# Forward pass of SwiGLU, differential attention, mLSTM and rotary attention layers

A Trainium2 kernel in Tile, and a series of changes to it. Each change is traced through the code, then its result is given.

`make_plan` lists the projection weights (all but the gate weights `gw`) as pieces of 1024 columns; `start` brings the first four and `load` the rest over `nc.sync` into the six `wraw` slots. `pump`, after `start` has done the first three, rounds each piece to a high part on ScalarE (`whi`) and subtracts to get the low part on VectorE (`wlo`). `products` runs twelve matmuls per piece into PSUM banks of tag "acc" and hands each finished chunk to an evacuation function. `step`, called once per piece, runs what `later` queued: first `pre`, then `pump`, then `post`. Tile supplies the semaphores and gives each tile its slot at its first write.

## The inputs

The reference program's inputs, by name, type and shape:

~~~text
x: float32 [1, 256, 1024]
positions: int32 [1, 256]
rel_bias: float32 [32, 4]
ffn1_norm: float32 [1, 1024]
ffn1_wg: float32 [1, 1024, 2816]
ffn1_wu: float32 [1, 1024, 2816]
ffn1_wd: float32 [1, 2816, 1024]
mix_norm: float32 [1, 1024]
w_in: float32 [1, 1024, 4096]
lambda_q1: float32 [1, 64]
lambda_k1: float32 [1, 64]
lambda_q2: float32 [1, 64]
lambda_k2: float32 [1, 64]
subln_g: float32 [1, 128]
w_fourier_out: float32 [1, 512, 1024]
w_attn_out: float32 [1, 512, 1024]
w_out: float32 [1, 1024, 1024]
ffn2_norm: float32 [1, 1024]
ffn2_wg: float32 [1, 1024, 2816]
ffn2_wu: float32 [1, 1024, 2816]
ffn2_wd: float32 [1, 2816, 1024]
final_norm: float32 [1024]
positions_2: int32 [1, 256]
norm_mix_2: float32 [2, 1024]
norm_ffn_2: float32 [2, 1024]
ffn_w_in_2: float32 [2, 1024, 5632]
ffn_w_out_2: float32 [2, 2816, 1024]
a_w_in_2: float32 [1, 1024, 3080]
a_b_gates_2: float32 [1, 8]
a_g_out_2: float32 [1, 4, 256]
a_w_out_2: float32 [1, 1024, 1024]
b_w_in_2: float32 [1, 1024, 3072]
b_g_q_2: float32 [1, 128]
b_g_k_2: float32 [1, 128]
b_w_out_2: float32 [1, 1024, 1024]
c_w_in_2: float32 [0, 1024, 6144]
c_g_out_2: float32 [0, 4, 512]
c_w_out_2: float32 [0, 2048, 1024]
d_w_in_2: float32 [0, 1024, 2048]
d_conv_w_2: float32 [0, 4, 1024]
d_conv_b_2: float32 [0, 1024]
d_w_gates_2: float32 [0, 4, 256, 512]
d_b_gates_2: float32 [0, 4, 512]
d_lru_2: float32 [0, 1024]
d_w_out_2: float32 [0, 1024, 1024]
~~~

## The kernel

This version passes the check below. Parts that the changes do not touch are left out, as marked.

~~~python
import math
from collections import deque
from contextlib import ExitStack
import numpy as np
import concourse.bacc as bacc
import concourse.bass as bass
import concourse.tile as tile
from concourse import mybir
from concourse.bass_utils import run_bass_kernel_spmd
F32 = mybir.dt.float32
F32R = mybir.dt.float32r
BF16 = mybir.dt.bfloat16
I32 = mybir.dt.int32
U8 = mybir.dt.uint8
AF = mybir.ActivationFunctionType
ALU = mybir.AluOpType
AX = mybir.AxisListType
PSUM = bass.MemoryType.PSUM
P = 128
S = 256
D = 1024
KB = D // P
FF = 2816
FB = FF // P
EPS = 1e-6
EPS_SUB = 1e-5
LAM_INIT = 0.8 - 0.6 * math.exp(-0.3 * 0)
BIG = 1.0e30
T5_LEAST = [1, 2, 3, 4, 5, 6, 7, 8, 12, 16, 23, 32, 46, 64, 91]
GAINS = ["ffn1_norm", "mix_norm", "ffn2_norm", "final_norm", "nm0", "nf0", "nm1", "nf1"]
C_GAIN = {n: i * KB for i, n in enumerate(GAINS)}
C_AG = 64
C_SUBG = 72
C_GQ = 73
C_GK = 74
C_REL = 76
C_LAM = 204
C_BG = 460
C_GQ32 = 468
C_GK32 = 500
C_INV = 532
C_FN = 564
NCST = C_FN + D
T_ID = 0
T_TRI = 128
T_ONE = 256
T_CMASK = 384
T_WMASK = 768
T_FC = 1024
T_DFT = 1280
T_SEL = 1796
NTAB = 2308
HS = S // 2 + 1
def tables():
# ... lines 55 to 68 left out
    f = np.outer(s, s[:HS]) % S * (2.0 * np.pi / S)
    sin = np.sin(f)
    sin[:, [0, HS - 1]] = 0.0
    t[:, T_DFT:T_DFT + 4 * HS] = np.stack([np.cos(f), sin], 1).reshape(2, P, 2 * HS).transpose(1, 0, 2).reshape(P, 4 * HS)
    for h in range(4):
        t[h, T_SEL + h * P:T_SEL + (h + 1) * P] = 1.0
    return t
class Net:
    def __init__(self, ctx, tc, a):
        self.tc, self.nc, self.a = tc, tc.nc, a
        pool = lambda name, bufs, **k: ctx.enter_context(tc.tile_pool(name=name, bufs=bufs, **k))
        self.cp = pool("consts", 1)
        self.wp = pool("wraw", 6)
        self.whp = pool("whi", 6)
        self.wlp = pool("wlo", 6)
        self.xp = pool("xres", 6)
        self.xsp = pool("xsplit", 8)
        self.hp = pool("hsplit", 26)
        self.tp = pool("tmp", 3)
        self.sp = pool("small", 3)
        self.ps = pool("psum", 8, space=PSUM)
        self.plan, self.pieces = [], []
        self.loaded = self.cast = self.done = 0
        self.jobs, self.credit = deque(), 0.0
        self.now, self.pre, self.post = 0, {}, {}
    def later(self, d, fn, post=False):
        (self.post if post else self.pre).setdefault(self.now + d, []).append(fn)
    def step(self, us):
        for fn in self.pre.pop(self.now, []):
            fn()
        self.pump()
        for fn in self.post.pop(self.now, []):
            fn()
        self.now += 1
        self.credit = self.credit + us if self.jobs else 0.0
        while self.jobs and self.credit >= self.jobs[0][0]:
            cost, job = self.jobs.popleft()
            self.credit -= cost
            job()
    def drain(self):
        while self.pre or self.post:
            for fn in self.pre.pop(self.now, []) + self.post.pop(self.now, []):
                fn()
            self.now += 1
    def flush_jobs(self):
        while self.jobs:
            self.jobs.popleft()[1]()
    AHEAD = 3
    def add_plan(self, name, order):
        for c, i in order:
            self.plan.append([name, self.a[name][c], i * 1024, 1024, None])
    @staticmethod
    def order(chunks, n, cross=0, width=2):
        chunks = list(chunks)
        head = sorted(((c, i) for c in chunks[:cross] for i in range(n)), key=lambda p: (p[1] // width, p[0], p[1]))
        return head + [(c, i) for c in chunks[cross:] for i in range(n)]
    def load(self, upto):
        while self.loaded < min(upto, len(self.plan)):
            name, src, o, m, _ = self.plan[self.loaded]
            raw = self.raw(self.loaded)
            self.nc.sync.dma_start(raw[:, :m], src[:, o:o + m])
            self.loaded += 1
    def raw(self, i):
        self.plan[i][4] = t = self.wp.tile([P, 1024], F32, name="wraw", tag="wraw")
        return t
    def pump(self):
        nc = self.nc
        self.load(self.done + self.AHEAD + 8)
        while self.cast < min(self.done + self.AHEAD + 1, len(self.plan)):
            name, src, o, m, raw = self.plan[self.cast]
            wh = self.whp.tile([P, 1024], F32R, name="whi", tag="whi")
            nc.scalar.activation(wh[:, :m], raw[:, :m], AF.Copy)
            self.pieces.append([name, wh, None, m])
            self.cast += 1
            if self.cast > 1:
                self.low(self.cast - 2)
        if self.cast == len(self.plan):
            self.low(self.cast - 1)
    def start(self):
        nc, a = self.nc, self.a
        raw = [self.raw(i) for i in range(4)]
        xt = [self.slot() for _ in range(KB // 2)]
        def part(q, i, c0=0, c1=1024):
            o = self.plan[i][2]
            q.dma_start(raw[i][:, c0:c1], self.plan[i][1][:, o + c0:o + c1])
        def load_xt(q, i):
            q.dma_start(xt[i].rearrange("p (b t) -> p b t", b=2), a["xt"][2 * i:2 * i + 2].rearrange("b p t -> p b t"))
        nc.scalar.dma_start(self.cst[:, :C_AG], a["cst"][:, :C_AG])
        load_xt(nc.sync, 0)
        part(nc.sync, 0, 0, 512)
        part(nc.sync, 0, 512)
        part(nc.sync, 1)
        part(nc.sync, 2)
        load_xt(nc.sync, 1)
        part(nc.sync, 3)
        load_xt(nc.sync, 2)
        load_xt(nc.sync, 3)
        nc.sync.dma_start(self.tbl[:, :T_CMASK], a["tbl"][:, :T_CMASK])
        for c in range(2):
            for tb in range(2):
                nc.sync.dma_start(self.x[c][tb], a["x"][tb * P:(tb + 1) * P, c * 512:(c + 1) * 512])
        self.loaded = 4
        xs = [self.xsp.tile([P, 2, S], F32R, name="xs", tag="xs") for _ in range(KB)]
        def split_x(n):
            g = self.gcol("ffn1_norm", n)
            src = xt[n // 2][:, (n % 2) * S:(n % 2 + 1) * S]
            self.split_hi(xs[n], src, g)
            return lambda: self.split_lo(xs[n], src, g)
        for i in range(3):
            w = [p.tile([P, 1024], F32R, name=t, tag=t) for p, t in ((self.whp, "whi"), (self.wlp, "wlo"))]
            self.pieces.append([self.plan[i][0], w[0], w[1], 1024])
            size = (512, 1024, 1024)[i]
            for o in range(0, 1024, size):
                lo = split_x(o // 512) if i == 0 else lambda: None
                c = slice(o, o + size)
                nc.scalar.activation(w[0][:, c], raw[i][:, c], AF.Copy)
                lo()
                nc.vector.tensor_sub(w[1][:, c], raw[i][:, c], w[0][:, c].bitcast(F32))
        self.cast = 3
        for n in range(2, KB):
            self.later(max(0, n // 2 - 2), lambda n=n: split_x(n)(), post=n > 3)
        return [(t[:, 0], t[:, 1]) for t in xs]
    def low(self, i):
        if self.pieces[i] and self.pieces[i][2] is None:
            name, src, o, m, raw = self.plan[i]
            wl = self.wlp.tile([P, 1024], F32R, name="wlo", tag="wlo")
            self.nc.vector.tensor_sub(wl[:, :m], raw[:, :m], self.pieces[i][1][:, :m].bitcast(F32))
            self.pieces[i][2] = wl
    def piece(self, name):
        while self.cast <= self.done + 1 and self.cast < len(self.plan):
            self.pump()
        self.low(self.done)
        nm, wh, wl, m = self.pieces[self.done]
        self.pieces[self.done] = None
        assert nm == name, (nm, name)
        self.done += 1
        return lambda o, k=P: (wh[:, o:o + k], wl[:, o:o + k])
    def bank(self):
        return self.ps.tile([P, 512], F32, name="acc", tag="acc")
    def aux(self):
        return self.bank()
    def tmp(self, tag, n=S, bufs=None):
        return self.tp.tile([P, n], F32, name=tag, tag=tag, **({"bufs": bufs} if bufs else {}))
    def tmp2(self, dt=F32):
        return self.tp.tile([P, 512], dt, name="t2", tag="t2", bufs=5)
    def col(self, name, n, bufs=None):
        return self.sp.tile([P, n], F32, name=name, tag=name, **({"bufs": bufs} if bufs else {}))
    def slot(self):
        return self.hp.tile([P, 512], F32, name="h", tag="h")
    def pair(self):
        return self.hp.tile([P, 2, S], F32R, name="h", tag="h")
    def splits(self):
        return [self.hp.tile([P, 512], F32R, name="h", tag="h") for _ in range(2)]
    def tab(self, c, n):
        return self.tbl[:, c:c + n]
    def gcol(self, name, k):
        c = C_GAIN[name] + k
        return self.cst[:, c:c + 1]
    def rsqrt(self, v, n, tag):
        nc = self.nc
        y = self.col(f"rsq{tag}", n)
        nc.gpsimd.tensor_tensor(y, v, self.mhalf[:, :n], ALU.pow)
        return y
    def split_hi(self, dst, src, gain=None):
        kw = {} if gain is None else {"scale": gain}
        self.nc.scalar.activation(dst[:, 0], src, AF.Copy, **kw)
    def split_lo(self, dst, src, gain=None):
        nc = self.nc
        if gain is None:
            nc.vector.tensor_sub(dst[:, 1], src, dst[:, 0].bitcast(F32))
        else:
            nc.vector.scalar_tensor_tensor(
                dst[:, 1], src, gain, dst[:, 0].bitcast(F32), ALU.mult, ALU.subtract)
    def turn_to(self, pt, src):
        for j in range(2):
            for tb in range(2):
                o = j * S + tb * P
                self.nc.tensor.transpose(pt[:, o:o + P], src[tb][:, j * P:(j + 1) * P], self.ident)
    def turned(self, src, scale=None, n=2):
        out = []
        for i in range(n):
            pt = self.aux()
            self.turn_to(pt, [s[:, i * S:(i + 1) * S] for s in src])
            t = self.slot()
            kw = {} if scale is None else {"scale": scale}
            self.nc.scalar.activation(t, pt, AF.Copy, **kw)
            out += [t[:, :S], t[:, S:]]
        return out
    def split_pair(self, pt):
        nc = self.nc
        hi, lo = self.splits()
        nc.scalar.activation(hi, pt, AF.Copy)
        nc.vector.tensor_sub(lo, pt, hi.bitcast(F32))
        return [(hi[:, j * S:(j + 1) * S], lo[:, j * S:(j + 1) * S]) for j in range(2)]
    def norm_new(self, gain, also=()):
        st = {"gain": gain, "xs": []}
        for k in ("ss",) + tuple(also):
            st[k] = self.col(k, 4, bufs=2)
        return st
    def square(self, src, acc):
        self.nc.scalar.activation(self.tmp2(), src, AF.Square, accum_out=acc)
    def norm_half(self, st, c, src):
        pts = []
        for i in range(2):
            pt = self.aux()
            self.turn_to(pt, [s[:, i * S:(i + 1) * S] for s in src])
            pts.append(pt)
        def split():
            for i in range(2):
                for j in range(2):
                    k = 4 * c + 2 * i + j
                    xs = self.xsp.tile([P, 2, S], F32R, name="xs", tag="xs")
# ... lines 281 to 284 left out
            for tb in range(2):
                self.square(src[tb], st["ss2" if "ss2" in st else "ss"][:, 2 * c + tb:2 * c + tb + 1])
        self.later(0, split, post=True)
    def meansq(self, ss, eps):
        v = self.col("nv", 2)
        self.nc.vector.tensor_add(v, ss[:, 0:2], ss[:, 2:4])
        self.nc.vector.tensor_scalar(v, v, 1.0 / D, eps, ALU.mult, ALU.add)
        return v
    def norm_end(self, st, d=1):
        def f():
            st["rc"] = self.rsqrt(self.meansq(st["ss"], EPS), 2, "n")
        self.later(d, f, post=True)
    def norm2_end(self, st):
        nc = self.nc
        r1 = self.col("r1s", 2, bufs=1)
        def first():
            nc.gpsimd.tensor_tensor(r1, self.meansq(st["ss"], EPS), self.mhalf[:, :2], ALU.pow)
        def second():
            v2 = self.meansq(st["ss2"], 0.0)
            nc.vector.tensor_mul(v2, v2, r1)
            nc.vector.tensor_mul(v2, v2, r1)
            nc.vector.tensor_scalar(v2, v2, EPS, None, ALU.add)
            st["rc"] = self.rsqrt(v2, 2, "n")
        def third():
            nc.vector.tensor_mul(st["rc"], st["rc"], r1)
        def residual(c):
            for tb in range(2):
                nc.vector.tensor_scalar(self.x[c][tb], self.x[c][tb], r1[:, tb:tb + 1], None, ALU.mult)
        self.later(1, first, post=True)
        self.later(2, second)
        self.later(3, third)
        for c in range(2):
            self.later(5 + c, lambda c=c: residual(c), post=True)
    def products(self, xs, name, order, n, evac, slack=0.0, skip=0):
        nc = self.nc
        accs = {}
        for at, (c, i) in enumerate(order):
            if i == 0:
                accs[c] = [self.bank() for _ in range(2)]
            get = self.piece(name)
            acc, last = accs[c], i == n - 1
            w = [get(kk * 512, 512) for kk in range(2)]
            def mm(tb, kk, lo):
                k = 2 * i + kk
                t = slice(tb * P, (tb + 1) * P)
                xh, xl = xs[k][0][:, t], xs[k][1][:, t]
                if lo:
                    nc.tensor.matmul(acc[tb], xh, w[kk][1], start=False, stop=last and kk == 1)
                else:
                    nc.tensor.matmul(acc[tb], xh, w[kk][0], start=k == 0, stop=False)
                    nc.tensor.matmul(acc[tb], xl, w[kk][0], start=False, stop=False)
            if self.now == 0:
                order_mm = [(tb, kk, lo) for kk in range(2) for lo in range(2) for tb in range(2)]
            elif last:
                order_mm = [(tb, kk, lo) for tb in range(2) for lo in range(2) for kk in range(2)]
            else:
                order_mm = [(tb, kk, lo) for lo in range(2) for kk in range(2) for tb in range(2)]
            for o in order_mm:
                mm(*o)
            if last:
                self.later(1, lambda c=c, acc=accs.pop(c): evac(c, acc))
            self.step(slack if at >= skip else 0.0)
    def residual(self, st, scale=None, gain=None, out=None):
        nc = self.nc
        def f(c, acc):
            for tb in range(2):
                x = self.x[c][tb]
                if scale is None:
                    nc.vector.tensor_add(x, acc[tb], x)
                else:
                    nc.vector.scalar_tensor_tensor(x, acc[tb], scale, x, ALU.mult, ALU.add)
                if out is not None:
                    nc.sync.dma_start(out[tb * P:(tb + 1) * P, c * 512:(c + 1) * 512], x)
            if st is not None and gain is None:
                self.norm_half(st, c, self.x[c])
            elif st is not None:
                new = [self.xp.tile([P, 512], F32, name="x", tag="x") for _ in range(2)]
                for tb in range(2):
                    nc.vector.tensor_mul(new[tb], self.x[c][tb], gain[:, c * 512:(c + 1) * 512])
                old = self.x[c]
                self.later(0, lambda: [self.square(old[tb], st["ss"][:, 2 * c + tb:2 * c + tb + 1]) for tb in range(2)],
                           post=True)
                self.x[c] = new
                self.norm_half(st, c, new)
        return f
    def ffn(self, st, up, dn, res, slack=(0.0, 0.0), cross=(2, 2)):
        nc = self.nc
        hs = []
        def evac(f, acc):
            ht = self.tp.tile([P, 2, S], F32, name="g", tag="g", bufs=3)
            for tb in range(2):
                r = st["rc"][:, tb:tb + 1]
                nc.scalar.activation(ht[:, tb], acc[tb][:, :S], AF.Silu, scale=r)
                nc.vector.scalar_tensor_tensor(ht[:, tb], acc[tb][:, S:], r, ht[:, tb], ALU.mult, ALU.mult)
            pt = self.aux()
            self.turn_to(pt, [ht[:, tb] for tb in range(2)])
            self.later(0, lambda: hs.extend(self.split_pair(pt)), post=True)
        n = FB // 2
        self.products(st["xs"], up, self.order(range(n), 4, *cross), 4, evac, slack[0], 8)
        self.products(hs, dn, self.order(range(2), n), n, res, slack[1])
    def t5_jobs(self):
        nc = self.nc
        T = {}
        def prepare():
            hi, lo = self.tmp2(I32)[:, :258], self.tmp2(I32)[:, :258]
            nc.vector.tensor_scalar(hi, self.pos[:, :258], 16, None, ALU.arith_shift_right)
            nc.vector.tensor_scalar(lo, self.pos[:, :258], 0xFFFF, None, ALU.bitwise_and)
            hf, lf = self.tmp2()[:, :258], self.tmp2()[:, :258]
            nc.vector.tensor_copy(hf, hi)
            nc.vector.tensor_copy(lf, lo)
            T.update(hf=hf, lf=lf, dist=self.cp.tile([P, 2 * S], F32, name="dist"),
                     side=self.cp.tile([P, 2 * S], BF16, name="side"))
        def distance():
            hf, lf, dist = T["hf"], T["lf"], T["dist"]
            for qb in range(2):
                d = self.tmp("sq")
                e = self.tmp("sq")
                nc.vector.tensor_scalar(d, hf[:, 2:258], hf[:, qb:qb + 1], 65536.0, ALU.subtract, ALU.mult)
                nc.vector.tensor_scalar(e, lf[:, 2:258], lf[:, qb:qb + 1], None, ALU.subtract)
                nc.vector.tensor_add(dist[:, qb * S:(qb + 1) * S], d, e)
        def sides():
            dist, side = T["dist"], T["side"]
            nc.vector.tensor_scalar(side, dist, 0.0, None, ALU.is_gt)
            nc.vector.scalar_tensor_tensor(dist, dist, -1.0, dist, ALU.mult, ALU.max)
            c = self.cst[:, C_REL + 64:C_REL + 128]
            nc.vector.tensor_sub(c, c, self.cst[:, C_REL:C_REL + 64])
            self.bias = self.cp.tile([P, 4, 2 * S], F32, name="t5bias")
        def least():
            for h in range(4):
                value(0, h, self.bias[:, h])
            lay(1, 0)
        def value(b, h, dst):
            c = C_REL + 4 * b + h
            nc.scalar.activation(dst, T["side"], AF.Identity, bias=self.cst[:, c:c + 1], scale=self.cst[:, c + 64:c + 65])
        def lay(b, i):
            if b < 16:
                T["v"] = [self.tmp2() for _ in range(2)]
                for j in range(2):
                    value(b, 2 * i + j, T["v"][j])
        def copy(b, i):
            if i == 0:
                T["m"] = self.tp.tile([P, 2 * S], U8, name="t5m", tag="t5m", bufs=1)
                nc.vector.tensor_scalar(T["m"], T["dist"], float(T5_LEAST[b - 1]), None, ALU.is_ge)
            v = T["v"]
            lay(b + i, 1 - i)
            for j in range(2):
                nc.vector.copy_predicated(self.bias[:, 2 * i + j], T["m"], v[j])
        self.jobs.extend([(1.5, prepare), (1.7, distance), (1.5, sides), (1.5, least)])
        for b in range(1, 16):
            for i in range(2):
                self.jobs.append((1.5 - 0.3 * i, lambda b=b, i=i: copy(b, i)))
    def lambda_prepare(self):
        nc = self.nc
        dots = self.col("ldot", 2, bufs=1)
        for i in range(2):
            o = C_LAM + 128 * i
            j = self.tmp("sq")[:, :64]
            nc.vector.tensor_mul(j, self.cst[:, o:o + 64], self.cst[:, o + 64:o + 128])
            nc.vector.tensor_reduce(dots[:, i:i + 1], j, axis=AX.X, op=ALU.add)
        nc.scalar.activation(dots, dots, AF.Exp)
        self.nlam = self.cp.tile([P, 1], F32, name="nlam")
        nc.vector.scalar_tensor_tensor(self.nlam, dots[:, 1:2], -LAM_INIT, dots[:, 0:1], ALU.add, ALU.subtract)
    def mixer(self, st, res):
# ... lines 448 to 451 left out
        def ev_qk(acc, dst, scale):
            t = [self.tmp2() for _ in range(2)]
            for tb in range(2):
                nc.scalar.activation(t[tb], acc[tb], AF.Copy, scale=rc(tb))
            self.later(0, lambda: dst.extend(self.turned(t, scale)), post=True)
        def ev_tm(acc, dst):
            for tb in range(2):
                t = self.slot()
                nc.scalar.activation(t, acc[tb], AF.Copy, scale=rc(tb))
                dst.append(t)
        tfc, dft = self.slot()[:, :S], [self.slot() for _ in range(2)]
# ... lines 463 to 468 left out
        def scores(h):
            sc[h] = [self.aux() for _ in range(2)]
            for qb in range(2):
                for m in range(2):
                    r = slice(64 * m, 64 * m + 64)
                    nc.tensor.matmul(sc[h][m][:, qb * S:(qb + 1) * S], q[h][r, qb * P:(qb + 1) * P], k[h][r, :],
                                     start=True, stop=True)
        ex = {}
        def softmax1(h):
# ... lines 478 to 489 left out
        def softmax2(h):
            for qb in range(2):
                s, sm = ex[h, qb]
                nc.vector.reciprocal(sm, sm)
                nc.vector.tensor_mul(sm[:, 1:2], sm[:, 1:2], self.nlam)
                a = self.tmp("at", bufs=3)
                nc.vector.tensor_scalar(a, s[:, :S], sm[:, 0:1], None, ALU.mult)
                nc.vector.scalar_tensor_tensor(a, s[:, S:], sm[:, 1:2], a, ALU.mult, ALU.add)
                at[h, qb] = a
        att = {}
        def turn_a(h):
            pt = self.aux()
            for qb in range(2):
                for kb in range(2):
                    o = kb * S + qb * P
                    nc.tensor.transpose(pt[:, o:o + P], at[h, qb][:, kb * P:(kb + 1) * P], self.ident)
            att[h] = self.tmp2()
            nc.scalar.activation(att[h], pt, AF.Copy)
        def attend(h):
            po = self.aux()
            for qb in range(2):
                for kb in range(2):
# ... lines 512 to 514 left out
            if h == 0:
                o_tm.extend(self.slot() for _ in range(2))
            for qb in range(2):
                nc.scalar.activation(o_tm[qb][:, h * P:(h + 1) * P], po[:, qb * P:(qb + 1) * P], AF.Copy)
        rs = {}
        def subnorm1(qb):
            sq = self.tmp2()
            nc.scalar.activation(sq, o_tm[qb], AF.Square)
            ss = self.col("dss", 4)
            nc.vector.tensor_reduce(ss, h4(sq), axis=AX.X, op=ALU.add)
            nc.vector.tensor_scalar(ss, ss, 1.0 / P, EPS_SUB, ALU.mult, ALU.add)
            rs[qb] = self.rsqrt(ss, 4, "d")
        def subnorm2(qb):
            r = rs[qb]
            nc.vector.tensor_scalar(r, r, 1.0 - LAM_INIT, None, ALU.mult)
            nc.vector.tensor_mul(h4(o_tm[qb]), h4(o_tm[qb]), r[:, :, None].to_broadcast([P, 4, P]))
# ... lines 531 to 542 left out
        def fourier1(g):
            ps = self.aux()
            for sb in range(2):
                nc.tensor.matmul(ps[:, :2 * HS], u[sb][:, g * P:(g + 1) * P], dft[sb][:, :2 * HS],
                                 start=sb == 0, stop=sb == 1)
            pq[g] = self.tmp2()
            nc.scalar.activation(pq[g][:, :2 * HS], ps[:, :2 * HS], AF.Copy)
# ... lines 550 to 563 left out
        def ev_gate(i, acc):
            for tb in range(2):
                sg[i, tb] = self.slot()
                nc.scalar.activation(sg[i, tb], acc[tb], AF.Sigmoid, scale=rc(tb))
# ... lines 568 to 586 left out
        def ev_a(c, acc):
            for tb in range(2):
                t[c, tb] = self.tmp2()
                nc.vector.tensor_mul(t[c, tb], acc[tb], sg[c, tb])
        def ev_b(c, acc):
            for tb in range(2):
                g = sg[2 + c, tb]
                nc.vector.tensor_mul(g, acc[tb], g)
                nc.vector.tensor_add(g, g, t[c, tb])
            pts = [self.aux() for _ in range(2)]
            for i in range(2):
                self.turn_to(pts[i], [sg[2 + c, tb][:, i * S:(i + 1) * S] for tb in range(2)])
            self.later(0, lambda: [merged.extend(self.split_pair(pt)) for pt in pts], post=True)
# ... lines 600 to 603 left out
    def mlstm(self, st, res):
        nc = self.nc
        xs = st["xs"]
        H = 4
        q, k = [], []
        v, so = {}, {}
        G = {}
# ... lines 611 to 613 left out
        def ev_qk(acc, dst, scale):
            t = [self.tmp2() for _ in range(2)]
            for tb in range(2):
                nc.scalar.activation(t[tb], acc[tb], AF.Copy, scale=rc(tb))
            self.later(0, lambda: dst.extend(self.turned(t, scale)), post=True)
        def ev_v(g, acc):
            for tb in range(2):
                v[g, tb] = self.slot()
                nc.scalar.activation(v[g, tb], acc[tb], AF.Copy, scale=rc(tb))
        def ev_o(g, acc):
            for tb in range(2):
                so[g, tb] = self.slot()
                nc.scalar.activation(so[g, tb], acc[tb], AF.Sigmoid, scale=rc(tb))
            for h in (2 * g, 2 * g + 1):
                out(h)
        gcol = lambda name: self.sp.tile([P, 2, H], F32, name=name, tag=name, bufs=1)
        flat = lambda ap: ap.rearrange("p t h -> p (t h)")
        two = self.sp.tile([16, 8], F32, name="two", tag="two", bufs=1)
        nc.vector.tensor_add(two, self.ident[:16, 0:8], self.ident[:16, 8:16])
        def gates1():
            gs = self.cp.tile([P, KB, 16], F32R, name="gs")
# ... lines 635 to 643 left out
        def gates1a():
            gl = self.sp.tile([P, 2, 8], F32, name="gl", tag="gl", bufs=1)
# ... lines 646 to 656 left out
        def gates1c():
            nc.vector.tensor_scalar(G["u1"], G["e"], 1.0, None, ALU.add)
            nc.scalar.activation(G["ln"], G["u1"], AF.Ln)
        def gates1b():
            f, e, u1, ln = G["gl"][:, :, 4:8], G["e"], G["u1"], G["ln"]
            d, lf = gcol("gd"), gcol("glf")
            nc.vector.tensor_scalar(d, u1, -1.0, None, ALU.add)
            nc.vector.tensor_sub(d, e, d)
            nc.vector.reciprocal(u1, u1)
            nc.vector.tensor_mul(d, d, u1)
            nc.vector.tensor_add(ln, ln, d)
            nc.vector.scalar_tensor_tensor(lf, f, 0.0, ln, ALU.min, ALU.subtract)
            G["lf"] = lf
        def gates2():
            lf = G["lf"]
            pb = self.aux()
            nc.tensor.matmul(pb[:, 0:4], self.tab(T_TRI, P), lf[:, 0], start=True, stop=True)
            nc.tensor.matmul(pb[:, 4:8], self.one, lf[:, 0], start=True, stop=False)
            nc.tensor.matmul(pb[:, 4:8], self.tab(T_TRI, P), lf[:, 1], start=False, stop=True)
            bc, ac = gcol("gb"), gcol("gA")
            nc.vector.tensor_copy(flat(bc), pb[:, 0:8])
            nc.vector.tensor_sub(ac, G["gl"][:, :, 0:4], bc)
            G.update(bc=bc, ac=ac, W=[])
        def gates2b():
            ac = G["ac"]
            pt = self.aux()
            for tb in range(2):
                nc.tensor.transpose(pt[:H, tb * P:(tb + 1) * P], ac[:, tb], self.ident)
            ar = self.sp.tile([H, S], F32, name="gar", tag="gar", bufs=1)
            mr = self.sp.tile([H, S], F32, name="gmr", tag="gmr", bufs=1)
            nc.vector.tensor_copy(ar, pt[:H, :S])
            nc.vector.tensor_tensor_scan(mr, ar, ar, 0.0, ALU.max, ALU.max)
            G["mr"] = mr
        def gates3():
            mr = G["mr"]
            pm = self.aux()
            for tb in range(2):
                nc.tensor.transpose(pm[:, 4 * tb:4 * tb + 4], mr[:, tb * P:(tb + 1) * P], self.ident[:H, :H])
            gd = gcol("ggd")
            nc.vector.tensor_add(flat(gd), flat(G["bc"]), pm[:, 0:8])
            nc.scalar.activation(gd, gd, AF.Exp, scale=-1.0)
            G["guard"] = gd
# ... lines 699 to 709 left out
        def score(h):
            sc = self.aux()
            nc.tensor.matmul(sc[:, :S], k[h][:, :P], q[h], start=True, stop=True)
            nc.tensor.matmul(sc[:, S:384], k[h][:, P:], q[h][:, P:], start=True, stop=True)
            nc.vector.tensor_mul(G["W"][h], sc[:, :384], G["W"][h])
# ... lines 715 to 752 left out
            def split():
                for j in range(2):
                    c = C_AG + 2 * h + j
                    m = self.pair()
                    self.split_hi(m, pt[:, j * S:(j + 1) * S], self.cst[:, c:c + 1])
                    self.split_lo(m, pt[:, j * S:(j + 1) * S], self.cst[:, c:c + 1])
                    ys.append((m[:, 0], m[:, 1]))
# ... lines 760 to 773 left out
    def rotary_prepare(self):
# ... lines 775 to 787 left out
        c3 = float(np.float32(two_pi - c1 - c2))
        def nearest(dst, src, unit):
            nc.vector.tensor_scalar(dst, src, 1.0 / unit, magic, ALU.mult, ALU.add)
            nc.vector.tensor_scalar(dst, dst, -magic, unit, ALU.add, ALU.mult)
        def reduce_by(x, turns):
            for c in (c1, c2, c3):
                for p in turns:
                    nc.vector.scalar_tensor_tensor(x, p, -c, x, ALU.mult, ALU.add)
# ... lines 796 to 812 left out
        self.cs2 = self.cp.tile([P, 2, 2, 16], F32, name="cs2")
        self.sn2 = self.cp.tile([P, 2, 2, 16], F32, name="sn2")
# ... lines 815 to 820 left out
    def moba(self, st, res):
# ... lines 822 to 826 left out
        def ev_qk1(isk, half, acc):
            for i in range(2):
                qT[isk, 2 * half + i] = self.slot()
            for tb in range(2):
                sq = self.tmp2()
                nc.scalar.activation(sq, acc[tb], AF.Square)
                ss = self.col("dss", 4)
                nc.vector.tensor_reduce(ss, hd(sq), axis=AX.X, op=ALU.add)
                nc.vector.tensor_scalar(ss, ss, st["r2"][:, tb:tb + 1], EPS, ALU.mult, ALU.add)
                rr[isk, half, tb] = self.rsqrt(ss, 4, "d")
# ... lines 837 to 850 left out
        def turn(isk, half, tb):
            t = qn[isk, half, tb]
            pt = self.aux()
            for h in range(4):
                nc.tensor.transpose(pt[:, h * P:(h + 1) * P], t[:, h * P:(h + 1) * P], self.ident)
            gc = C_GK if isk else C_GQ
            for i in range(2):
                dst = qT[isk, 2 * half + i].rearrange("p (h t) -> p h t", h=2)
                nc.scalar.activation(dst[:, :, tb * P:(tb + 1) * P], hd(pt)[:, 2 * i:2 * i + 2], AF.Copy,
                                     scale=self.cst[:, gc:gc + 1])
        def ev_v(g, acc):
            for tb in range(2):
                v[g, tb] = self.slot()
                nc.scalar.activation(v[g, tb], acc[tb], AF.Copy, scale=st["rc"][:, tb:tb + 1])
        def square_r():
            st["r2"] = r2 = self.col("br2", 2, bufs=1)
            nc.vector.scalar_tensor_tensor(r2, st["rc"], 1.0 / P, st["rc"], ALU.mult, ALU.mult)
        prob, pts, ys = {}, {}, []
        parts = ((0, slice(0, P)), (1, slice(P, 384)))
        scs, es = {}, {}
        def scores(h):
            o = (h % 2) * S
            qq, kk = qT[0, h // 2][:, o:o + S], qT[1, h // 2][:, o:o + S]
            sc = self.aux()
            nc.tensor.matmul(sc[:, :P], qq[:, :P], kk[:, :P], start=True, stop=True)
            nc.tensor.matmul(sc[:, P:384], qq[:, P:], kk, start=True, stop=True)
            scs[h] = sc
        def softmax1(h):
# ... lines 879 to 888 left out
        def softmax2(h):
            s, sm = es[h]
            nc.vector.reciprocal(sm, sm)
            for tb, c in parts:
                nc.vector.tensor_scalar(s[:, c], s[:, c], sm[:, tb:tb + 1], None, ALU.mult)
            prob[h] = s
        def turn_p(h):
            pt = self.aux()
            for o in (0, P, 2 * P):
                nc.tensor.transpose(pt[:, o:o + P], prob[h][:, o:o + P], self.ident)
            pts[h] = self.slot()
            nc.scalar.activation(pts[h][:, :384], pt[:, :384], AF.Copy)
        def attend(h):
            c = slice((h % 4) * P, (h % 4 + 1) * P)
            po = self.aux()
            nc.tensor.matmul(po[:, :S], v[h // 4, 0][:, c], pts[h][:, :S], start=True, stop=False)
            nc.tensor.matmul(po[:, P:S], v[h // 4, 1][:, c], pts[h][:, S:384], start=False, stop=True)
            m = self.pair()
            self.split_hi(m, po[:, :S])
            self.split_lo(m, po[:, :S])
            ys.append((m[:, 0], m[:, 1]))
        at_ = lambda d, f, *x: self.later(d, lambda: f(*x), post=True)
        self.norm_end(st)
        self.later(3, square_r, post=True)
        def ev_qk(isk, half):
            def f(acc):
                ev_qk1(isk, half, acc)
                at_(1, ev_qk2, isk, half, 0, acc)
                at_(2, ev_qk2, isk, half, 1, acc)
                at_(3, turn, isk, half, 0)
                at_(4, turn, isk, half, 1)
            return f
        for h in range(8):
            b = (13, 14, 16, 17, 21, 21, 22, 22)[h]
# ... lines 923 to 934 left out
    def make_plan(self):
        o, n = self.order, FB // 2
        add = self.add_plan
        add("f1_up", o(range(n), 4, 3, 1)), add("f1_dn", o(range(2), n))
        add("w_in", o(range(8), 4, 2))
        for c in range(2):
            add("w_fo", [(c, 0), (c, 1)]), add("w_ao", [(c, 0), (c, 1)])
        add("w_out", o(range(2), 4, 2))
        add("f2_up", o(range(n), 4, 2)), add("f2_dn", o(range(2), n))
        add("a_w_in", o(range(6), 4, 2)), add("a_w_out", o(range(2), 4, 2))
        add("g0_up", o(range(n), 4, 2)), add("g0_dn", o(range(2), n))
        add("b_w_in", o(range(6), 4, 2)), add("b_w_out", o(range(2), 4, 2))
        add("g1_up", o(range(n), 4, 2)), add("g1_dn", o(range(2), n))
    def run(self):
        nc, a = self.nc, self.a
        self.make_plan()
        self.cst = self.cp.tile([P, NCST], F32, name="cst")
        self.tbl = self.cp.tile([P, T_FC], F32, name="tbl")
        self.pos = self.cp.tile([P, 260], I32, name="pos")
        self.gw = self.cp.tile([P, KB, 8], F32, name="gw")
        self.mhalf = self.cp.tile([P, 8], F32, name="mhalf")
        self.ident = self.tab(T_ID, P)
        self.one = self.tab(T_ONE, P)
        self.x = [[self.xp.tile([P, 512], F32, name="x", tag="x") for _ in range(2)] for _ in range(2)]
        nc.gpsimd.memset(self.mhalf, -0.5)
        z = self.tmp("sq")
        nc.vector.memset(z, 0.0)
        nc.scalar.activation(self.tmp("sq")[:, :8], z[:, :8], AF.Copy)
        junk = self.bank()
        for _ in range(10):
            nc.tensor.matmul(junk[:, :P], z[:, :P], z[:, P:], start=True, stop=True)
        st = self.norm_new("ffn1_norm")
        st["xs"] = self.start()
        for c in range(2):
            for tb in range(2):
                self.later(3 + 2 * c + tb, lambda c=c, tb=tb: self.square(
                    self.x[c][tb], st["ss"][:, 2 * c + tb:2 * c + tb + 1]), post=True)
        self.norm_end(st, 7)
        def constants():
            nc.sync.dma_start(self.cst[:, C_AG:], a["cst"][:, C_AG:])
            nc.sync.dma_start(self.pos, a["pos"])
            nc.sync.dma_start(self.tbl[:, T_CMASK:], a["tbl"][:, T_CMASK:T_FC])
            nc.sync.dma_start(self.gw, a["a_w_gates"])
        self.later(3, constants, post=True)
        self.t5_jobs()
        nx = self.norm_new("mix_norm")
        self.ffn(st, "f1_up", "f1_dn", self.residual(nx, 0.5), slack=(0.8, 0.9), cross=(3, 1))
        st, nx = nx, self.norm_new("ffn2_norm")
        self.mixer(st, self.residual(nx))
        st, nx = nx, self.norm_new("nm0", ("ss2",))
        self.norm_end(st)
        self.ffn(st, "f2_up", "f2_dn", self.residual(nx, 0.5, gain=self.cst[:, C_FN:]))
        st, nx = nx, self.norm_new("nf0")
        self.mlstm(st, self.residual(nx))
        self.jobs.append((8.0, self.rotary_prepare))
        st, nx = nx, self.norm_new("nm1")
        self.norm_end(st)
        self.ffn(st, "g0_up", "g0_dn", self.residual(nx), slack=(1.0, 1.0))
        st, nx = nx, self.norm_new("nf1")
        self.moba(st, self.residual(nx))
        self.norm_end(nx)
        self.ffn(nx, "g1_up", "g1_dn", self.residual(None, out=a["out"]))
        self.drain()
def layout(inp):
    f = {k: np.asarray(v) for k, v in inp.items()}
    def blocks(w, cols):
        k = w.shape[0] // P
        return [np.ascontiguousarray(w[:, c].reshape(k, P, -1).transpose(1, 0, 2)).reshape(P, -1) for c in cols]
    def groups(w):
        return np.stack(blocks(w, [slice(c, c + 512) for c in range(0, w.shape[1], 512)]))
    def gated(g, u):
        return np.concatenate([m[:, c:c + S] for c in range(0, FF, S) for m in (g, u)], 1)
    r = {}
    x = f["x"][0]
    r["x"] = x
    r["xt"] = np.ascontiguousarray(x.T).reshape(KB, P, S)
    r["f1_up"] = groups(gated(f["ffn1_wg"][0], f["ffn1_wu"][0]))
    r["f1_dn"] = groups(f["ffn1_wd"][0])
    r["f2_up"] = groups(gated(f["ffn2_wg"][0], f["ffn2_wu"][0]))
    r["f2_dn"] = groups(f["ffn2_wd"][0])
    for i in range(2):
        w = f["ffn_w_in_2"][i]
        r[f"g{i}_up"] = groups(gated(w[:, :FF], w[:, FF:]))
        r[f"g{i}_dn"] = groups(f["ffn_w_out_2"][i])
    w = f["w_in"][0]
    r["w_in"] = groups(np.concatenate([w[:, 512:2048], w[:, :512], w[:, 2048:]], 1))
    r["w_fo"] = groups(f["w_fourier_out"][0])
    r["w_ao"] = groups(f["w_attn_out"][0])
    r["w_out"] = groups(f["w_out"][0])
    w = f["a_w_in_2"][0]
    r["a_w_in"] = groups(w[:, :3072])
    r["a_w_gates"] = np.ascontiguousarray(w[:, 3072:].reshape(KB, P, 8).transpose(1, 0, 2))
    r["a_w_out"] = groups(f["a_w_out_2"][0])
    w = f["b_w_in_2"][0]
    r["b_w_in"] = groups(np.concatenate([w[:, 0:512], w[:, 1024:1536], w[:, 512:1024], w[:, 1536:]], 1))
    r["b_w_out"] = groups(f["b_w_out_2"][0])
    c = np.zeros((P, NCST), np.float32)
    g = {"ffn1_norm": f["ffn1_norm"][0], "mix_norm": f["mix_norm"][0], "ffn2_norm": f["ffn2_norm"][0],
         "final_norm": f["final_norm"], "nm0": f["norm_mix_2"][0], "nf0": f["norm_ffn_2"][0],
         "nm1": f["norm_mix_2"][1], "nf1": f["norm_ffn_2"][1]}
    for n, v in g.items():
        c[:, C_GAIN[n]:C_GAIN[n] + KB] = v.reshape(KB, P).T
    c[:, C_AG:C_AG + KB] = f["a_g_out_2"][0].reshape(KB, P).T
    c[:, C_SUBG] = f["subln_g"][0]
    for col, col32, nm in ((C_GQ, C_GQ32, "b_g_q_2"), (C_GK, C_GK32, "b_g_k_2")):
        c[:32, col] = 1.0
        c[32:, col] = f[nm][0][32:]
        c[:, col32:col32 + 32] = f[nm][0][:32]
    c[:, C_REL:C_REL + 128] = f["rel_bias"].reshape(-1)
    for i, nm in enumerate(("lambda_q1", "lambda_k1", "lambda_q2", "lambda_k2")):
        c[:, C_LAM + 64 * i:C_LAM + 64 * (i + 1)] = f[nm][0]
# ... lines 1046 to 1049 left out
    pos = np.empty((P, 260), f["positions"].dtype)
    pos[:, 0:2] = f["positions"][0].reshape(2, P).T
    pos[:, 2:258] = f["positions"][0]
    pos[:, 258:260] = f["positions_2"][0].reshape(2, P).T
    r["pos"] = pos
    r["tbl"] = tables()
    return r
def build(arrays):
    nc = bacc.Bacc("TRN2", target_bir_lowering=False, num_devices=1)
    a = {n: nc.dram_tensor(n, v.shape, mybir.dt.from_np(v.dtype), kind="ExternalInput").ap() for n, v in arrays.items()}
    a["out"] = nc.dram_tensor("out", (S, D), F32, kind="ExternalOutput").ap()
    with tile.TileContext(nc) as tc:
        with ExitStack() as ctx:
            with tc.manual_schedule():
                Net(ctx, tc, a).run()
    return nc
def kernel(**inputs):
    arrays = layout(inputs)
    nc = build(arrays)
    r = run_bass_kernel_spmd(nc, [arrays], core_ids=[0])
    out = np.asarray(r.results[0]["out"])
    return out.reshape(1, S, D)
~~~

## The check

Each version is built for the chip and then run in the instruction-level simulator with its race detector on. The run must end, and the outputs must be finite and agree with the reference within bounds. A version can fail by a data race (a PSUM bank conflict among them), a semaphore race, a deadlock, NaN or inf, wrong values, a read of memory that it has not written, or a refusal by the build. The simulator fills memory that was never written with NaN and refuses most reads of bytes that still belong to an earlier tile. Tile gives a tile its slot at its first write; tiles of one tag take their slots in the order in which the code first writes them, while other ready work may be reordered; a deadlock over slots is found when the kernel is built.

## Change 1, to the kernel above

~~~diff
--- before.py
+++ after.py
@@ -87,6 +87,7 @@
         self.tp = pool("tmp", 3)
         self.sp = pool("small", 3)
         self.ps = pool("psum", 8, space=PSUM)
+        self.dp = pool("dram", 4, space=bass.MemoryType.DRAM)
         self.plan, self.pieces = [], []
         self.loaded = self.cast = self.done = 0
         self.jobs, self.credit = deque(), 0.0
@@ -133,7 +134,7 @@
         return t
     def pump(self):
         nc = self.nc
-        self.load(self.done + self.AHEAD + 8)
+        self.load(self.done + self.AHEAD + 6)
         while self.cast < min(self.done + self.AHEAD + 1, len(self.plan)):
             name, src, o, m, raw = self.plan[self.cast]
             wh = self.whp.tile([P, 1024], F32R, name="whi", tag="whi")
@@ -254,6 +255,27 @@
             self.nc.scalar.activation(t, pt, AF.Copy, **kw)
             out += [t[:, :S], t[:, S:]]
         return out
+    def turn_far(self, src, take):
+        nc = self.nc
+        sq = self.tp.tile([P, 512], F32, name="g", tag="g", bufs=4)
+        nc.vector.transpose(sq.rearrange("p (b t i) -> p b t i", t=2, i=32), src.rearrange("p t (b i) -> p b t i", i=32))
+        far = self.dp.tile([P, 512], F32, name="far", tag="far")
+        out = self.tp.tile([P, 512], F32, name="g", tag="g", bufs=4)
+        def read():
+            for b in range(4):
+                nc.sync.dma_start(out[32 * b:32 * b + 32].rearrange("p (q x) -> p q x", q=4),
+                                  far.rearrange("(q i) (b x) -> b i q x", q=4, b=4)[b])
+        self.later(1, lambda: nc.sync.dma_start(far, sq))
+        self.later(3, read)
+        self.later(5, lambda: take(out), post=True)
+    def split_far(self, out):
+        nc = self.nc
+        hi, lo = self.splits()
+        src = out.rearrange("p (q k j) -> p k q j", q=4, j=32)
+        to = lambda t: t.rearrange("p (k q j) -> p k q j", q=4, j=32)
+        nc.scalar.activation(to(hi), src, AF.Copy)
+        nc.vector.tensor_sub(to(lo), src, to(hi).bitcast(F32))
+        return [(hi[:, j * S:(j + 1) * S], lo[:, j * S:(j + 1) * S]) for j in range(2)]
     def split_pair(self, pt):
         nc = self.nc
         hi, lo = self.splits()
@@ -371,14 +393,12 @@
         nc = self.nc
         hs = []
         def evac(f, acc):
-            ht = self.tp.tile([P, 2, S], F32, name="g", tag="g", bufs=3)
+            ht = self.tp.tile([P, 2, S], F32, name="g", tag="g", bufs=4)
             for tb in range(2):
                 r = st["rc"][:, tb:tb + 1]
                 nc.scalar.activation(ht[:, tb], acc[tb][:, :S], AF.Silu, scale=r)
                 nc.vector.scalar_tensor_tensor(ht[:, tb], acc[tb][:, S:], r, ht[:, tb], ALU.mult, ALU.mult)
-            pt = self.aux()
-            self.turn_to(pt, [ht[:, tb] for tb in range(2)])
-            self.later(0, lambda: hs.extend(self.split_pair(pt)), post=True)
+            self.turn_far(ht, lambda t: hs.extend(self.split_far(t)))
         n = FB // 2
         self.products(st["xs"], up, self.order(range(n), 4, *cross), 4, evac, slack[0], 8)
         self.products(hs, dn, self.order(range(2), n), n, res, slack[1])
@@ -1002,6 +1022,8 @@
         return [np.ascontiguousarray(w[:, c].reshape(k, P, -1).transpose(1, 0, 2)).reshape(P, -1) for c in cols]
     def groups(w):
         return np.stack(blocks(w, [slice(c, c + 512) for c in range(0, w.shape[1], 512)]))
+    def turned(w):
+        return groups(w.reshape(-1, 4, 2, 32, w.shape[1]).transpose(0, 2, 1, 3, 4).reshape(w.shape))
     def gated(g, u):
         return np.concatenate([m[:, c:c + S] for c in range(0, FF, S) for m in (g, u)], 1)
     r = {}
@@ -1009,13 +1031,13 @@
     r["x"] = x
     r["xt"] = np.ascontiguousarray(x.T).reshape(KB, P, S)
     r["f1_up"] = groups(gated(f["ffn1_wg"][0], f["ffn1_wu"][0]))
-    r["f1_dn"] = groups(f["ffn1_wd"][0])
+    r["f1_dn"] = turned(f["ffn1_wd"][0])
     r["f2_up"] = groups(gated(f["ffn2_wg"][0], f["ffn2_wu"][0]))
-    r["f2_dn"] = groups(f["ffn2_wd"][0])
+    r["f2_dn"] = turned(f["ffn2_wd"][0])
     for i in range(2):
         w = f["ffn_w_in_2"][i]
         r[f"g{i}_up"] = groups(gated(w[:, :FF], w[:, FF:]))
-        r[f"g{i}_dn"] = groups(f["ffn_w_out_2"][i])
+        r[f"g{i}_dn"] = turned(f["ffn_w_out_2"][i])
     w = f["w_in"][0]
     r["w_in"] = groups(np.concatenate([w[:, 512:2048], w[:, :512], w[:, 2048:]], 1))
     r["w_fo"] = groups(f["w_fourier_out"][0])
~~~

The change moves the FFN's turn of `ht` from TensorE and PSUM to 32×32 VectorE transposes and a DRAM round trip, reorders the down-projection rows, and shortens the load-ahead. Two things are to be checked: whether the feature order that `turn_far` and `split_far` leave in `hs` equals the row order from `turned`, and whether four "g" slots serve `ht`, `sq` and `out` without a circular wait.

`nc.vector.transpose` flips each 32×32 block on its own (the Trainium skill, "VectorE: DVE Perf Modes"). So `sq[32q+i]`, column 64B+32t+j, holds feature 32B+i of token 128t+32q+j. `read` puts B = 2b+k on partitions 32b+i of `out`, and `split_far` moves column 128q+64k+32t+j to 256k+128t+32q+j. Pair k holds feature 64b+32k+i on partition 32b+i. `turned` moves row 64b+32k+i to 128k+32b+i, the same order.

In the first `ffn`, `evac` runs at `now` 10, 11, 12, 16. Chunks 0 and 1 fill four "g" slots; chunk 2 reuses the two that the transposes freed. The `out` tiles at 13, 14, 15 take the slots of chunk 2's `ht` and the first two `sq`, whose `far` writes stand at 11 and 12. Chunk 3 takes the third `sq` and the first `out`, split at 15. Later evacuations, two or four steps apart, meet at most one live `out`.

With `done` = d, `load` reaches piece d+8 and needs the slot of d+2, which `low` frees in the same `pump`. In code order the release that a DMA waits for stands before any later DMA, so nothing it needs is queued behind it on `nc.sync`.

Verdict: it passes the check.

Result: the version passed the check.

## Change 2, on top of change 1

~~~diff
--- before.py
+++ after.py
@@ -1031,9 +1031,9 @@
     r["x"] = x
     r["xt"] = np.ascontiguousarray(x.T).reshape(KB, P, S)
     r["f1_up"] = groups(gated(f["ffn1_wg"][0], f["ffn1_wu"][0]))
-    r["f1_dn"] = turned(f["ffn1_wd"][0])
+    r["f1_dn"] = groups(f["ffn1_wd"][0])
     r["f2_up"] = groups(gated(f["ffn2_wg"][0], f["ffn2_wu"][0]))
-    r["f2_dn"] = turned(f["ffn2_wd"][0])
+    r["f2_dn"] = groups(f["ffn2_wd"][0])
     for i in range(2):
         w = f["ffn_w_in_2"][i]
         r[f"g{i}_up"] = groups(gated(w[:, :FF], w[:, FF:]))
~~~

The change lays out `f1_dn` and `f2_dn` with `groups` instead of `turned`, and leaves the device code and the `g{i}_dn` weights as they are. Two things are to be checked: whether the rows of `f1_dn` and `f2_dn` stand in the feature order that `split_far` gives `hs`, and whether the rows of `g{i}_dn` stand in that same order.

`turn_far` and `split_far` leave feature 64b+32k+i of each 256-feature chunk on partition 32b+i of pair k. `products` multiplies `xs[k]` by the block that `get(kk * 512, 512)` returns, with `k = 2 * i + kk`, so pair k of chunk f meets block 2f+k. `groups` cuts rows with `reshape(k, P, -1)`, so partition 32b+i of that block now holds row 128k+32b+i of the chunk.

The two agree only where 64b+32k = 128k+32b, that is b = 3k. This is true for (k, b) = (0, 0) and (1, 3): 64 features of each 256 meet their own row, and 192 are multiplied by another feature's row. Both `f1_dn` and `f2_dn` sums are therefore wrong in all 11 chunks.

`g{i}_dn` still goes through `turned`, whose row 128k+32b+i is feature 64b+32k+i, so those two products pair correctly. Their input is already spoiled, because `residual(nx, 0.5)` added the wrong sums into `self.x`. Shapes are unchanged, so nothing is refused; the output is finite and wrong.

Verdict: it gives wrong values.

Result: the version gave wrong values.

~~~text
output 0 (1, 256, 1024): relative error 1.412e+00 (under 2e-2 is asked for); farthest at (0, 211, 19): -32.60441207885742 for 48.22642517089844
~~~

## Change 3, on top of change 1

~~~diff
--- before.py
+++ after.py
@@ -87,7 +87,6 @@
         self.tp = pool("tmp", 3)
         self.sp = pool("small", 3)
         self.ps = pool("psum", 8, space=PSUM)
-        self.dp = pool("dram", 4, space=bass.MemoryType.DRAM)
         self.plan, self.pieces = [], []
         self.loaded = self.cast = self.done = 0
         self.jobs, self.credit = deque(), 0.0
@@ -134,7 +133,7 @@
         return t
     def pump(self):
         nc = self.nc
-        self.load(self.done + self.AHEAD + 6)
+        self.load(self.done + self.AHEAD + 8)
         while self.cast < min(self.done + self.AHEAD + 1, len(self.plan)):
             name, src, o, m, raw = self.plan[self.cast]
             wh = self.whp.tile([P, 1024], F32R, name="whi", tag="whi")
@@ -393,12 +392,14 @@
         nc = self.nc
         hs = []
         def evac(f, acc):
-            ht = self.tp.tile([P, 2, S], F32, name="g", tag="g", bufs=4)
+            ht = self.tp.tile([P, 2, S], F32, name="g", tag="g", bufs=3)
             for tb in range(2):
                 r = st["rc"][:, tb:tb + 1]
                 nc.scalar.activation(ht[:, tb], acc[tb][:, :S], AF.Silu, scale=r)
                 nc.vector.scalar_tensor_tensor(ht[:, tb], acc[tb][:, S:], r, ht[:, tb], ALU.mult, ALU.mult)
-            self.turn_far(ht, lambda t: hs.extend(self.split_far(t)))
+            pt = self.aux()
+            self.turn_to(pt, [ht[:, tb] for tb in range(2)])
+            self.later(0, lambda: hs.extend(self.split_pair(pt)), post=True)
         n = FB // 2
         self.products(st["xs"], up, self.order(range(n), 4, *cross), 4, evac, slack[0], 8)
         self.products(hs, dn, self.order(range(2), n), n, res, slack[1])
@@ -1022,8 +1023,6 @@
         return [np.ascontiguousarray(w[:, c].reshape(k, P, -1).transpose(1, 0, 2)).reshape(P, -1) for c in cols]
     def groups(w):
         return np.stack(blocks(w, [slice(c, c + 512) for c in range(0, w.shape[1], 512)]))
-    def turned(w):
-        return groups(w.reshape(-1, 4, 2, 32, w.shape[1]).transpose(0, 2, 1, 3, 4).reshape(w.shape))
     def gated(g, u):
         return np.concatenate([m[:, c:c + S] for c in range(0, FF, S) for m in (g, u)], 1)
     r = {}
@@ -1031,13 +1030,13 @@
     r["x"] = x
     r["xt"] = np.ascontiguousarray(x.T).reshape(KB, P, S)
     r["f1_up"] = groups(gated(f["ffn1_wg"][0], f["ffn1_wu"][0]))
-    r["f1_dn"] = turned(f["ffn1_wd"][0])
+    r["f1_dn"] = groups(f["ffn1_wd"][0])
     r["f2_up"] = groups(gated(f["ffn2_wg"][0], f["ffn2_wu"][0]))
-    r["f2_dn"] = turned(f["ffn2_wd"][0])
+    r["f2_dn"] = groups(f["ffn2_wd"][0])
     for i in range(2):
         w = f["ffn_w_in_2"][i]
         r[f"g{i}_up"] = groups(gated(w[:, :FF], w[:, FF:]))
-        r[f"g{i}_dn"] = turned(f["ffn_w_out_2"][i])
+        r[f"g{i}_dn"] = groups(f["ffn_w_out_2"][i])
     w = f["w_in"][0]
     r["w_in"] = groups(np.concatenate([w[:, 512:2048], w[:, :512], w[:, 2048:]], 1))
     r["w_fo"] = groups(f["w_fourier_out"][0])
~~~

The change returns `evac` to `turn_to` and `split_pair`, restores `groups`, three "g" slots and the longer load-ahead, and removes `self.dp`, while the definitions of `turn_far` and `split_far` stay. Two things are to be checked: whether no executed path reaches `turn_far`, which names `self.dp`, and whether all four down-projection weights stand in the feature order that `split_pair` gives `hs`.

`self.dp` is read by one line, `far = self.dp.tile(...)`, inside `turn_far`. Python looks the attribute up only when that line runs. The kernel above has no `turn_far`, so none of its lines can call it; the version it starts from added the method with one caller, the line in `evac` that this diff removes. `split_far` was named only in that line's lambda. Both are now unused definitions.

`turn_to` writes the transpose of columns 128j to 128j+127 of `ht` to `pt[:, j * S:]`. Hence `split_pair` gives pair j feature 128j+p on partition p. `groups` reshapes rows to `(k, P)` and stores row 256f+128j+p on partition p of block 2f+j. Piece f carries blocks 2f and 2f+1, and `products` reads `xs[k]` with `k = 2 * i + kk`. `f1_dn`, `f2_dn`, `g0_dn` and `g1_dn` all use `groups`, so all four agree.

With `done` = d, `load` reaches d+10 and waits for `low(d+4)`, two pumps later. No `far` write or read is now issued on `nc.sync`, so the work ahead of that `low` needs none queued behind the load; every line that runs is one of the kernel above, which passes.

Verdict: it passes the check.

Result: the version passed the check.

## Change 4, on top of change 1

~~~diff
--- before.py
+++ after.py
@@ -134,7 +134,7 @@
         return t
     def pump(self):
         nc = self.nc
-        self.load(self.done + self.AHEAD + 6)
+        self.load(self.done + self.AHEAD + 8)
         while self.cast < min(self.done + self.AHEAD + 1, len(self.plan)):
             name, src, o, m, raw = self.plan[self.cast]
             wh = self.whp.tile([P, 1024], F32R, name="whi", tag="whi")
~~~

The change makes `pump` call `load` two pieces further ahead, while `wraw` keeps six slots and `turn_far` still issues its DMAs on `nc.sync`. Two things are to be checked: whether the `wraw` slot each load waits for is freed by work that needs no later DMA on `nc.sync`, and whether the `far` write and reads can still complete before `split_far` and the "g" slots need them.

With `done` = d, `load` now reaches piece d+10, which takes the `wraw` slot of piece d+4. The same `pump` casts up to d+3 and calls `low` up to d+2, so that slot is released by `low(d+4)`, two pumps on. In the first `ffn`, `done` is `now`+1: at `now` 14 the load is piece 25, pieces 19 to 24 hold the six slots, and `low(19)` comes in the `pump` of `now` 16.

Chunk 2's `evac` runs at `now` 12, so its `read` is issued on `nc.sync` at 15, behind load 25. A DMA's wait is taken by the issuing sequencer before dispatch (the Trainium skill, "DMA: Bandwidth & Descriptors"), so this `out` is not written while load 25 waits.

Chunk 3's `evac` runs at 16, before that `pump`. Its `ht` is the next "g" tile after `out` and gets no slot earlier. VectorE is strict FIFO (the Trainium skill, "PSUM — Partial Sum Buffer"), and the multiply into `ht` stands ahead of `low(19)`. Load 25 waits for `low(19)`, that for `ht`, `ht` for `out`, and `out` for load 25.

Verdict: it deadlocks.

Result: the version deadlocked.

~~~text
DeadlockException: Deadlock detected!
Tile wraw_544 (needed by I-545, InstDMACopy from kernel.py::130) is waiting for a slot of tag 'wraw' (without tag= or offset=, a tile's tag is its name) of pool 'wraw' (bufs=6); all of that tag's slots are held by wraw_372, wraw_390, wraw_427, wraw_455, wraw_495, wraw_518.
If the tiles on a line above must be live at the same time, raise bufs= for their tag or give some of them another tag.
  line 1090, in kernel: nc = build(arrays)
  line 1083, in build: with tile.TileContext(nc) as tc:
~~~

## Change 5, on top of change 1

~~~diff
--- before.py
+++ after.py
@@ -1037,7 +1037,7 @@
     for i in range(2):
         w = f["ffn_w_in_2"][i]
         r[f"g{i}_up"] = groups(gated(w[:, :FF], w[:, FF:]))
-        r[f"g{i}_dn"] = turned(f["ffn_w_out_2"][i])
+        r[f"g{i}_dn"] = groups(f["ffn_w_out_2"][i])
     w = f["w_in"][0]
     r["w_in"] = groups(np.concatenate([w[:, 512:2048], w[:, :512], w[:, 2048:]], 1))
     r["w_fo"] = groups(f["w_fourier_out"][0])
~~~

The change lays out the two `g{i}_dn` weights with `groups` instead of `turned`, and leaves `f1_dn`, `f2_dn` and the device code as they are. Two things are to be checked: whether every `ffn` call fills `hs` in the row order of the down-projection weight it is given, and whether `groups` gives `g{i}_dn` the shape and chunking that `add_plan` slices.

Every `ffn` call runs the same `evac`, and `split_far` gives each the same order: partition 32b+i of pair k holds feature 64b+32k+i of the chunk. `f1_dn` and `f2_dn` come from `turned`, which stores row 64b+32k+i at 128k+32b+i, so the first two calls pair each feature with its own row. `g0_dn` and `g1_dn` now come from `groups`, where partition 32b+i of block 2f+k holds row 128k+32b+i. Equality needs b = 3k, which two of the eight 32-row groups meet. In each of the 11 chunks 192 of 256 features are multiplied by a wrong row.

`turned` only permutes rows and then calls `groups`, so the shape is the same either way: 2 chunks of 128 partitions by 22·512 = 11264 columns. `add_plan` cuts these into 11 pieces of 1024, and nothing is refused or read out of range.

The `g0_dn` sum is added to `self.x` and feeds the last mixer. The `g1_dn` sum is added by `residual(None, out=a["out"])` just before the store. The output is finite and wrong.

Verdict: it gives wrong values.

Result: the version gave wrong values.

~~~text
output 0 (1, 256, 1024): relative error 1.282e+00 (under 2e-2 is asked for); farthest at (0, 240, 1021): -44.37445831298828 for 30.925233840942383
~~~
